# A change to a kernel

A Trainium2 kernel in raw Bass. Each change is traced through the code before it is run; then its result is given, and at the end why.

## The inputs

From the reference program:

~~~python
D_MODEL = 1024
BATCH = 1
SEQ = 256
DEPTH = 1
GLA_HEADS = 4
GLA_DK = 64
GLA_DV = 128
GLA_GATE_RANK = 16
GLA_GATE_TEMP = 16.0
GLA_CHUNK = 64
SWA_HEADS = 8
SWA_KV_HEADS = 2
SWA_HEAD_DIM = 64
SWA_WINDOW = 128
SWA_BLOCK = 128
PEER_HEADS = 8
PEER_N_KEYS = 128
PEER_N_EXPERTS = PEER_N_KEYS * PEER_N_KEYS
PEER_QUERY_DIM = 256
PEER_TOPK = 16
PEER_TOKEN_BLOCK = 128
RMS_EPS = 1e-6
GLA_QK_WIDTH = GLA_HEADS * GLA_DK
GLA_WIDTH = GLA_HEADS * GLA_DV
SWA_WIDTH = SWA_HEADS * SWA_HEAD_DIM
SWA_KV_WIDTH = SWA_KV_HEADS * SWA_HEAD_DIM
MIX_WIDTH = GLA_WIDTH + SWA_WIDTH
IN_WIDTH = 2 * GLA_QK_WIDTH + GLA_WIDTH + GLA_GATE_RANK + GLA_WIDTH + SWA_WIDTH + 2 * SWA_KV_WIDTH
DEPTH_2 = 2
N_HEADS = 8
HEAD_DIM = D_MODEL // N_HEADS
Q_LORA = 256
KV_LORA = 128
IDX_HEADS = 8
IDX_DIM = 64
IDX_TOPK_MAX = 256
N_KV_GROUPS = 2
HEADS_PER_GROUP = N_HEADS // N_KV_GROUPS
CMP_LEN = 32
CMP_STRIDE = 16
CMP_HID = 256
SLC_BLK = 64
N_SLC_MAX = 16
WIN = 512
D_FF = 4 * D_MODEL
Q_BLK = 128
def setup_inputs(seed=0):
    out = dict(first_inputs(seed))
    for name, value in second_inputs(seed + 1).items():
        if name != "x":
            out[name + "_2"] = value
    return out
def setup_inputs(seed=0):
    import zlib
    import numpy as np
    out = dict(_drawn_inputs(seed))
    spreads = {}
    factors = {'norm2_g': 3.291,
     'b_gla_alpha': 2.944,
     'gla_norm_g': 3.818,
     'swa_norm_g': 3.269,
     'g_attn_2': 2.708,
     'g_mlp_2': 15.709,
     'a_g_q_lat_2': 3.11,
     'a_g_kv_lat_2': 8.0,
     'a_g_k_idx_2': 3.164,
     'g_kv_shared_2': 200.0,
     'cmp_pos_k_2': 28.37,
     'g_final_2': 175.449,
     'cmp_pos_v_2': 64.0}
    for name, (base, spread) in spreads.items():
        noise = np.random.default_rng([zlib.crc32(name.encode()), seed]).standard_normal(out[name].shape)
        drawn = base * np.exp(spread * noise) if base else spread * noise
        out[name] = __import__('jax').numpy.asarray(drawn.astype(out[name].dtype))
    for name, factor in factors.items():
        out[name] = (out[name] * factor).astype(out[name].dtype)
    return out
~~~

## The kernel

This version passes the check below. Parts that the changes do not touch are left out, as marked.

~~~python
from contextlib import ExitStack
import concourse.bass as bass
from concourse import mybir
ALU = mybir.AluOpType
ACT = mybir.ActivationFunctionType
F32 = mybir.dt.float32
BF16 = mybir.dt.bfloat16
F32R = mybir.dt.float32r
U32 = mybir.dt.uint32
I32 = mybir.dt.int32
AX = mybir.AxisListType.X
P = 128
T = 256
TT = T // P
D = 1024
# ... lines 16 to 19 left out
GH, GK, GV, CHUNK, SUB = 4, 64, 128, 64, 16
# ... lines 21 to 24 left out
SH, SD = 8, 64
PH, NKEY, TOPK = 8, 128, 16
NH, HD = 8, 128
IH, IDIM, ITOP = 8, 64, 64
QL = 256
NB = 32
CL, CS, NCMP = 32, 16, 15
HID = 256
FF = 4096
BROW = 384
_COUNTS = [("w_in", 18), ("w_out", 8), ("peer_q", 16), ("peer_u", 128),
           ("peer_v", 128), ("a_in", 4), ("uq", 2), ("q_idx", 1), ("uk", 1), ("uv", 1), ("a_o", 8), ("mlp0", 64),
           ("kv", 8), ("kv_t", 4), ("w1k", 8), ("w1v", 8), ("w2", 1), ("b_in", 8), ("b_o", 8), ("mlp1", 64)]
SLOT, _n = {}, 0
for _name, _k in _COUNTS:
    SLOT[_name] = _n
    _n += _k
# ... lines 42 to 47 stand in the diff
for _name, _k in _USES:
    USE[_name] = _n
    _n += _k
SPLIT, _n = {}, 0
for _name, _k in _COUNTS:
    if _name in ("w_out", "peer_q", "peer_u", "peer_v", "a_o", "mlp0", "kv", "b_in", "b_o", "mlp1"):
        SPLIT[_name] = _n
        _n += _k
XSPLIT = {n: i for i, n in enumerate(["w_out", "peer", "a_o", "mlp0", "kv", "b_in", "b_o", "mlp1"])}
KV_TILES = (0, 1, 2, 3, 4, 5, 8, 9, 6, 7, 10, 11)
BODY = 8
_COLS = [("b_ada", 48), ("n1", 8), ("n2", 8), ("b_alpha", 2), ("gla_g", 4), ("swa_g", 4), ("fin", 8),
         ("attn", 16), ("mlp", 16), ("q_lat", 2), ("kv_lat", 1), ("k_idx", 1), ("kv_sh", 8), ("fin2", 8),
         ("pos_k", 32), ("pos_v", 32)]
COL, _n = {}, 0
for _name, _k in _COLS:
    COL[_name] = _n
# ... lines 65 to 75 left out
        for k in ("swa", "dsa", "nsa")}
OUTNO = []
for _u in UNITS:
    OUTNO.append((OUTNO[-1] if OUTNO else -1) + (1 if _u[4] else 0))
SEMS = """inputs_loaded consts_made casts_made c_silu ada_used chain_dve chain_act chain_pool slots_used evacs alr_psum
alr_copied z_psum squares sums roots normed la_parts ex_ready ex_done gla_ops kl_psum kl_copied gla_scores
# ... lines 82 to 88 stand in the diff
cmp_t_copied out_ready out_stored""".split()
def build(nc, xT_d, c_d, cols_d, ada_d, weights_d, small_d, alpha_d, keys_d, relb_d, onehot_d, sinks_d, out_d):
    ctx = ExitStack()
    with ctx:
        place = {"next": -(-nc.sbuf_base // 64) * 64}
        def sb(name, shape, dt=F32, offset=None):
            size = {F32: 4, F32R: 4, BF16: 2}[dt]
            for k in shape[1:]:
                size *= k
            assert offset is not None or place["next"] + size <= nc.sbuf_usable_end
            if offset is None:
                offset = place["next"]
                place["next"] += -(-size // 64) * 64
            where[name] = offset
            return nc.alloc_sbuf_tensor_at(name, shape, dt, offset=offset)
        where = {}
# ... lines 105 to 109 left out
        ring_hi = sb("ring_hi", [P, 2, D], F32R)
        big = sb("big", [P, NKEY, T])
        XT = sb("XT", [P, C, T])
        Xh, Xl = sb("Xh", [P, C, T], F32R), sb("Xl", [P, C, T], F32R)
        scr = sb("scr", [P, 2 * D])
        sq = sb("sq", [P, C, T])
        R = sb("R", [P, 3 * T])
        tk = sb("tk", [P, 2304])
        ones = sb("ones", [P, P])
        ident = sb("ident", [P, P])
        iota = sb("iota", [P, P])
        zeros = sb("zeros", [P, T], BF16)
        cols = sb("cols", [P, NCOL])
# ... lines 123 to 129 stand in the diff
        at = {"front": 0, "back": 0}
        def area(part, *dims):
            n = 1
            for d in dims:
                n *= d
            v = bigf[:, at[part]:at[part] + n]
            at[part] += -(-n // 16) * 16
            assert at[part] <= NKEY * T
            if len(dims) == 2:
                v = v.rearrange("p (a b) -> p a b", b=dims[1])
            elif len(dims) == 3:
                v = v.rearrange("p (a b c) -> p a b c", b=dims[1], c=dims[2])
# ... lines 142 to 159 stand in the diff
        qg, kg = area("front", HP, T), area("front", HP, T)
        rs = area("front", GH, T)
        qs, ks = area("front", 4, T), area("front", T)
        vg, vs = area("front", TT, GH, P), area("front", TT, P)
        zb, zab, zln, la = (area("front", HP, T) for _ in range(4))
        B = area("front", HP, T)
# ... lines 166 to 193 left out
        KV = area("back", 12, T)
# ... lines 195 to 209 left out
        HTb = area("back", C, T)
        act_h, act_l = area_r("act_h", 4, T), area_r("act_l", 4, T)
        pacc = ctx.enter_context(nc.psum_tensor("pacc", [P, C, T], F32))
        paccf = pacc[:, :, :].rearrange("p a b -> p (a b)")
# ... lines 214 to 219 stand in the diff
        def column(name, i=0):
            return cols[:, COL[name] + i:COL[name] + i + 1]
        def strided(view, dims):
            a = view.ap
            return bass.AP(tensor=view.tensor, offset=view.offset, ap=[list(a[0])] + [list(d) for d in dims])
        def spread(keys):
            a = keys.ap
            return bass.AP(tensor=keys.tensor, offset=keys.offset, ap=[list(a[0]), [1, 4], [0, P]])
        def score_psum(u):
# ... lines 229 to 234 stand in the diff
            return paccf[rows, (1024, 0)[w % 2]:(1024, 0)[w % 2] + P]
        def keys_of(u):
            return P if UNITS[u][1] == 0 else T
        def tick(g, per_round, base):
            return base if g is None else g * per_round + base
        halves = (slice(0, 512), slice(512, D))
        def split_high(act, name, k, g=None):
            n = SLOT[name] + k
            act.wait_ge(slot_full[n % RING], tick(g, BODY // RING * 16, 16 * (n // RING + 1)))
            act.wait_ge(s["slots_used"], tick(g, BODY, n - 1))
            for half in halves:
                nc.scalar.activation(ring_hi[:, n % 2, half], ring[:, n % RING, half], ACT.Copy).then_inc(s["split_hi"], 1)
        def split_low(eng, api, name, k, g=None):
            n = SLOT[name] + k
            for j, half in enumerate(halves):
                eng.wait_ge(s["split_hi"], tick(g, 2 * BODY, 2 * (SPLIT[name] + k) + j + 1))
                api.tensor_tensor(ring_lo[:, n % RING, half], ring[:, n % RING, half],
                                  ring_hi[:, n % 2, half], ALU.subtract).then_inc(s["split_lo"], 1)
        block = ctx.enter_context(nc.Block())
        @block.sync
        def _(sp):
            for k in range(RING):
                sp.dma_start(ring[:, k, :], weights_d[k, :, :]).then_inc(slot_full[k], 16)
            with sp.Fori(1, NSLOT // RING) as g:
                for k in range(RING):
                    sp.wait_ge(s["slots_used"], g * RING + (k + 1 - RING))
                    sp.dma_start(ring[:, k, :], weights_d[bass.ds(g * RING + k, 1), :, :].rearrange("a p n -> (a p) n"))\
                        .then_inc(slot_full[k], 16)
            sp.wait_ge(s["out_ready"], 1)
            sp.dma_start(out_d, sq[:, :, :].rearrange("p a b -> p (a b)")).then_inc(s["out_stored"], 16)
            sp.wait_ge(s["out_stored"], 16)
        @block.gpsimd
        def _(pool):
            n = [0]
            def step(ins):
                n[0] += 1
                ins.then_inc(s["chain_pool"], 1)
                pool.wait_ge(s["chain_pool"], n[0])
# ... lines 273 to 288 left out
            nc.gpsimd.affine_select(out=ndist, in_=ndist, compare_op=ALU.is_ge, fill=NEG, base=-1,
                                    pattern=[[1, T]], channel_multiplier=-1).then_inc(s["consts_made"], 1)
            with pool.Fori(1, MOD // ARING) as g:
                for k in range(ARING):
# ... lines 293 to 320 stand in the diff
                src = bass.AP(tensor=row_dram.tensor, offset=h * P * BROW + P - 1, ap=[[BROW - 1, P], [1, T]])
                pool.dma_start(Bt[:, h, :], src).then_inc(s["bias_loaded"], 16)
            pool.dma_start(small, small_d[:, :, 16:48]).then_inc(s["bias_loaded"], 16)
            step(nc.gpsimd.memset(cmask, 1.0))
# ... lines 325 to 344 left out
        def _(pe):
            mm = nc.tensor.matmul
            def wait_slot(n):
                pe.wait_ge(slot_full[n % RING], 16 * (n // RING + 1))
            def project(n, e, rhs):
                wait_slot(n)
                if e >= 2:
                    pe.wait_ge(s["evacs"], e - 1)
# ... lines 353 to 355 left out
                last.then_inc(s["slots_used"], 1)
            def project_tokens(n, e, lhs):
                wait_slot(n)
                pe.wait_ge(s["evacs"], e - 1)
# ... lines 360 to 363 left out
                last.then_inc(s["slots_used"], 1)
            def norm_sum(k, chunks=C):
                pe.wait_ge(s["squares"], k)
                for c in range(chunks):
                    last = mm(pn[:, 0:T], ones[:, :], sq[:, c, :], start=(c == 0), stop=(c == chunks - 1))
                last.then_inc(s["sums"], 1)
            def split_ready(name, k, half, g):
                pe.wait_ge(s["split_lo"], tick(g, 2 * BODY, 2 * (SPLIT[name] + k) + half + 1))
            def three(out, n, w, xh, xl, start, stop):
                mm(out, ring_hi[:, n % 2, w], xh, start=start, stop=False, skip_group_check=True)
                mm(out, ring_hi[:, n % 2, w], xl, start=False, stop=False, skip_group_check=True)
                return mm(out, ring_lo[:, n % RING, w], xh, start=False, stop=stop, skip_group_check=True)
            def up_slot(name, k, e, g, per_round, x=None):
                n = SLOT[name] + k
                pe.wait_ge(s["evacs"], tick(g, per_round, e - 1))
                for c in range(C):
                    if c % 4 == 0:
                        split_ready(name, k, c // 4, g)
                        if x is not None:
                            pe.wait_ge(s["x_split"], 2 * XSPLIT[x] + c // 4 + 1)
                    last = three(entry(e), n, slice(c * P, (c + 1) * P), Xh[:, c, :], Xl[:, c, :], c == 0, c == C - 1)
                last.then_inc(s["slots_used"], 1)
            def down_slot(name, k, xh, xl, g):
                n = SLOT[name] + k
                for m in range(C):
                    if m % 4 == 0:
                        split_ready(name, k, m // 4, g)
                    last = three(pacc[:, m, :], n, slice(m * P, (m + 1) * P), xh, xl, False, False)
                last.then_inc(s["slots_used"], 1)
            def attend(kind, query, keys, values, extra=None):
# ... lines 394 to 408 left out
                def products(u):
# ... lines 410 to 497 left out
            mm(pn[:, :], ones[:, :], sq[:, 2:4, :], start=True, stop=True).then_inc(s["sums"], 1)
# ... lines 499 to 516 left out
            def key_scores(i):
                pe.wait_ge(s["evacs"], USE["peer_q"] + i + 1)
                if i >= 4:
                    pe.wait_ge(s["peer_copied"], i - 3)
                for tt in range(TT):
                    last = mm(paccf[:, i % 4 * 512 + tt * P:i % 4 * 512 + (tt + 1) * P], sq[:, i % 4, tt * P:(tt + 1) * P],
                              keysT[:, (i % 2) * P:(i % 2 + 1) * P], start=True, stop=True)
                last.then_inc(s["peer_scored"], 1)
            for i in range(2 * PH):
                up_slot("peer_q", i, USE["peer_q"] + i, None, 0, "peer" if i == 0 else None)
# ... lines 527 to 533 stand in the diff
            for tt in range(TT):
                for q in range(3):
# ... lines 536 to 555 stand in the diff
                              skip_group_check=True)
                return last
            def close_acc():
                for b in range(2 * 4):
# ... lines 560 to 571 stand in the diff
            pe.wait_ge(s["normed"], NORM["attn0"])
            for i in range(4):
                project(SLOT["a_in"] + i, USE["a_in"] + i, HTb)
            pe.wait_ge(s["bias_loaded"], 16 * (NH + 1))
            for tt in range(TT):
# ... lines 577 to 579 left out
            last.then_inc(s["widx_psum"], 1)
# ... lines 581 to 584 left out
            mm(pm[:, :], ones[:, :], sq[:, 2:4, :], start=True, stop=True).then_inc(s["sums"], 1)
            pe.wait_ge(s["normed"], NORM["lat"])
            for i in range(2):
# ... lines 588 to 593 left out
                last.then_inc(s["slots_used"], 1)
            n, e = SLOT["q_idx"], USE["q_idx"]
            wait_slot(n)
            pe.wait_ge(s["evacs"], e)
# ... lines 598 to 601 left out
            last.then_inc(s["slots_used"], 1)
# ... lines 603 to 610 left out
            last.then_inc(s["slots_used"], 1)
            pe.wait_ge(s["evacs"], e + 2)
# ... lines 613 to 629 left out
            last.then_inc(s["slots_used"], 1)
            for i in range(C):
                up_slot("a_o", i, USE["a_o"] + i, None, 0, "a_o" if i == 0 else None)
            def mlp(name):
# ... lines 634 to 637 left out
                pe.wait_ge(s["x_split"], 2 * XSPLIT[name] + 2)
# ... lines 639 to 653 left out
            for kv in range(2):
                for i in range(8):
# ... lines 656 to 660 left out
                    last.then_inc(s["slots_used"], 1)
# ... lines 662 to 677 left out
            last.then_inc(s["slots_used"], 1)
# ... lines 679 to 713 left out
        def _(act):
            n = [0]
            def step(ins):
                n[0] += 1
                ins.then_inc(s["chain_act"], 1)
                act.wait_ge(s["chain_act"], n[0])
            def f(out, in_, func, **k):
                return nc.scalar.activation(out, in_, func, **k)
# ... lines 722 to 734 left out
            def attend(kind, out_of):
# ... lines 736 to 750 left out
                def outs(u):
                    if UNITS[u][5]:
                        rows, dst = out_of(u)
# ... lines 754 to 764 left out
            for dst, src in ((cs, c_d.partition_broadcast(P)), (XT[:, :, :], xT_d), (cols[:, :], cols_d), (walr, small_d[:, :, 0:16]),
                             (walpha[0:16, :], alpha_d), (keysT, keys_d), (relb[0:NB, :], relb_d),
                             (oneh[0:NB, :], onehot_d), (sinks[:, :], sinks_d.partition_broadcast(P))):
                act.dma_start(dst, src).then_inc(s["inputs_loaded"], 16)
# ... lines 769 to 772 left out
            for h in range(NH):
                act.wait_ge(s["row_psum"], h + 1)
                f(brow[:, h, :], (pm, pn)[h % 2][:, 0:BROW], ACT.Copy).then_inc(s["row_copied"], 1)
# ... lines 776 to 779 left out
            f(alr[0:16, :], pm[0:16, 0:T], ACT.Copy).then_inc(s["alr_copied"], 1)
# ... lines 781 to 787 left out
            for i in range(18):
                e = USE["w_in"] + i
                src = entry(e)
# ... lines 791 to 811 left out
            f(kp, kp, ACT.Exp, scale=inv).then_inc(s["ex_done"], 1)
            act.wait_ge(s["kl_psum"], 1)
            f(klT, paccf[:, 512:1024].rearrange("p (a b c) -> p a b c", a=HP, b=TT), ACT.Copy).then_inc(s["kl_copied"], 1)
            act.wait_ge(s["intra_psum"], 1)
            for par in range(2):
                dst = og.rearrange("p h (a b t) -> p h a b t", a=2, b=2)[:, :, :, par, :]
# ... lines 818 to 824 left out
            f(Rg[:, 512:1024], pn[:, :], ACT.Sqrt, scale=1.0 / GV, bias=eps[:, 0:1]).then_inc(s["roots"], 1)
# ... lines 826 to 841 left out
            act.wait_ge(s["x_ready"], 1)
# ... lines 843 to 847 left out
            def scores_copy(i):
                act.wait_ge(s["peer_scored"], i + 1)
                if i >= 4:
                    act.wait_ge(s["peer_read"], i - 3)
                f(scr[:, i % 4 * T:(i % 4 + 1) * T], paccf[:, i % 4 * 512:i % 4 * 512 + T], ACT.Copy)\
                    .then_inc(s["peer_copied"], 1)
            for i in range(2 * PH):
# ... lines 855 to 858 left out
                evac(SLOT["peer_q"] + i, sq[:, i % 4, :], entry(USE["peer_q"] + i))
                if i >= 2:
                    scores_copy(i - 2)
            scores_copy(2 * PH - 2)
# ... lines 863 to 882 stand in the diff
            Rl = R[:, 0:768].rearrange("p (q t) -> p q t", q=3)
            for tt in range(TT):
# ... lines 885 to 904 stand in the diff
            act.wait_ge(s["x_ready"], 3)
            squares(XT[:, :, :], sq[:, :, :])
            root(NORM["attn0"])
            for i in range(4):
                evac(SLOT["a_in"] + i, (cq[:, 0, :], cq[:, 1, :], ckv, ki)[i], entry(USE["a_in"] + i))
            act.wait_ge(s["evacs"], USE["a_in"] + 4)
# ... lines 911 to 913 left out
            act.wait_ge(s["widx_psum"], 1)
            f(wi, pm[:, 0:TT * IH].rearrange("p (a b) -> p a b", a=TT), ACT.Copy,
              scale=float(IH) ** -0.5 * float(IDIM) ** -0.5).then_inc(s["widx_copied"], 1)
            act.wait_ge(s["sums"], NORM["lat"])
            f(R[:, 0:T], pn[:, 0:T], ACT.Sqrt, scale=1.0 / QL, bias=eps[:, 0:1])
            f(R[:, T:3 * T], pm[:, :], ACT.Sqrt, scale=1.0 / P, bias=eps[:, 0:1]).then_inc(s["roots"], 1)
            for i in range(2):
                act.wait_ge(s["slots_used"], SLOT["uq"] + i + 1)
                last = f(qT[:, 4 * i:4 * i + 4, :], pacc[:, 4 * i:4 * i + 4, :], ACT.Copy)
            last.then_inc(s["q_copied"], 1)
            act.wait_ge(s["slots_used"], SLOT["q_idx"] + 1)
            for j in range(2):
                f(qi[:, 2 * j:2 * j + 2, :], pu[:, (USE["q_idx"] + j) % 2, :].rearrange("p (a b) -> p a b", a=2), ACT.Copy)\
                    .then_inc(s["evacs"], 1)
            act.wait_ge(s["ckv_psum"], 1)
            f(ckvT, pn[:, 0:T].rearrange("p (a b) -> p a b", a=TT), ACT.Copy).then_inc(s["ckv_copied"], 1)
            act.wait_ge(s["slots_used"], SLOT["uk"] + 1)
            f(qa, pacc[:, :, :], ACT.Copy, scale=float(HD) ** -0.5).then_inc(s["qabs_copied"], 1)
# ... lines 932 to 939 left out
            act.wait_ge(s["slots_used"], SLOT["uv"] + 1)
# ... lines 941 to 943 left out
            def mlp(name, x_no, tiles):
                act.wait_ge(s["x_ready"], x_no)
# ... lines 946 to 949 left out
                def hidden_tile(k, g=None):
                    j, done = k % 4, (k // BODY) * 4 + k % 4
                    act.wait_ge(s["slots_used"], tick(g, BODY, SLOT[name] + k + 1))
                    f(relu_t[:, j, :], entry(USE[name] + j), ACT.Relu).then_inc(s["evacs"], 1)
                    act.wait_ge(s["evacs"], tick(g, 4, USE[name] + done + 1))
                    f(act_t[:, j, :], relu_t[:, j, :], ACT.Square).then_inc(s["act_f32"], 1)
                    act.wait_ge(s["act_f32"], tick(g, 4, tiles + done + 1))
                    f(act_h[:, j, :], act_t[:, j, :], ACT.Copy).then_inc(s["act_hi"], 1)
# ... lines 958 to 971 left out
            act.wait_ge(s["x_ready"], 5)
# ... lines 973 to 983 left out
            for kv in range(2):
                act.wait_ge(s["slots_used"], SLOT[("w1k", "w1v")[kv]] + 8)
                f(hgelu[0:2 * NCMP, kv, :], (pm, pn)[kv][0:2 * NCMP, 0:HID], ACT.Gelu_apprx_tanh).then_inc(s["hid_gelu"], 1)
            act.wait_ge(s["hid_psum"], 1)
            f(hid.rearrange("p a b c -> p (a b) c"),
              paccf[:, 0:P].rearrange("p (a c) -> p a c", c=32)[:, :, 0:2 * NCMP], ACT.Copy).then_inc(s["hid_copied"], 1)
            act.wait_ge(s["slots_used"], SLOT["w2"] + 1)
            f(kc, pm[:, 64:64 + 2 * NCMP], ACT.Copy).then_inc(s["kc_copied"], 1)
# ... lines 992 to 998 left out
            f(gates, pm[:, 0:TT * 24].rearrange("p (a b) -> p a b", a=TT), ACT.Exp, scale=-1.0).then_inc(s["gate_exp"], 1)
# ... lines 1000 to 1002 left out
            f(pcT, pm[:, 0:T].rearrange("p (a b) -> p a b", a=TT), ACT.Copy).then_inc(s["cmp_t_copied"], 1)
# ... lines 1004 to 1015 left out
        def _(dve):
            v = nc.vector
            n = [0]
            def step(ins):
                n[0] += 1
                ins.then_inc(s["chain_dve"], 1)
                dve.wait_ge(s["chain_dve"], n[0])
# ... lines 1023 to 1120 left out
            for par in range(2):
                dst = pm_sb.rearrange("p (a b) c d -> p a b c d", b=2)[:, :, par, :, :]
# ... lines 1123 to 1141 left out
            for par in range(2):
                src = paccf[:, 512 + par * 512:1024 + par * 512].rearrange("p (a t) -> p a t", a=2)[:, :, CHUNK:T]
                dst = ogh[:, :, par, CHUNK:T]
# ... lines 1145 to 1153 left out
            v.tensor_tensor(og, og, rs, ALU.mult).then_inc(s["gla_done"], 1)
# ... lines 1155 to 1169 left out
            v.tensor_copy(stats[:, 0:1], stats[:, 0:1]).then_inc(s["normed"], 1)
            x_low("w_out", os_, 1)
            def residual(name, gate=None):
                for i in range(C):
# ... lines 1174 to 1176 left out
                    dve.wait_ge(s["slots_used"], SLOT[name] + i + 1)
                    if gate is None:
                        v.tensor_tensor(XT[:, i, :], entry(e), XT[:, i, :], ALU.add).then_inc(s["evacs"], 1)
                    else:
                        v.scalar_tensor_tensor(XT[:, i, :], entry(e), gate(i), XT[:, i, :], ALU.mult, ALU.add)\
                            .then_inc(s["evacs"], 1)
                dve.wait_ge(s["evacs"], USE[name] + C)
                v.tensor_copy(stats[:, 0:1], stats[:, 0:1]).then_inc(s["x_ready"], 1)
# ... lines 1185 to 1194 left out
            lists = tk[:, 1536:2304].rearrange("p (q a c) -> p q a c", q=3, a=TT)
            sqf = sq[:, :, :].rearrange("p a b -> p (a b)")
# ... lines 1197 to 1210 left out
            for i in range(2 * PH):
                h, half = i // 2, i % 2
                dve.wait_ge(s["peer_copied"], i + 1)
                best16([(scr[:, i % 4 * T + tt * P:i % 4 * T + (tt + 1) * P], vv[:, tt, half, h, :], iu[:, tt, half, h, :],
                         sqf[:, 1024 + tt * P:1024 + (tt + 1) * P]) for tt in range(TT)]).then_inc(s["peer_read"], 1)
                dve.wait_ge(s["peer_read"], i + 1)
            step(v.tensor_copy(tk[:, 512:1024], tk[:, 512:1024].bitcast(U32)))
            cand = scr[:, :]
            for tt in range(TT):
                a = strided(tk[:, tt * 256:tt * 256 + 1], [[16, PH], [1, 16], [0, 16]])
                b = strided(tk[:, tt * 256 + 128:tt * 256 + 129], [[16, PH], [0, 16], [1, 16]])
                step(v.tensor_tensor(cand.rearrange("p (a b c) -> p a b c", a=PH, b=16), a, b, ALU.add))
                step(best16([(cand[:, h * 256:(h + 1) * 256], gs[:, tt, h, :], ci[:, tt, h, :],
                              sqf[:, h * 256:(h + 1) * 256]) for h in range(PH)]))
            cif = tk[:, 1280:1536].bitcast(U32)
# ... lines 1226 to 1241 stand in the diff
            v.tensor_tensor(g3, g3, strided(mx[:, 0:1], [[1, 16], [0, 16]]), ALU.subtract).then_inc(s["gate_logits"], 1)
            dve.wait_ge(s["gates_exp"], 1)
            step(v.tensor_reduce(mx, g3, AX, ALU.add))
            step(v.reciprocal(mx, mx))
# ... lines 1246 to 1284 stand in the diff
                                              ALU.mult, ALU.add)
            last.then_inc(s["x_ready"], 1)
            dve.wait_ge(s["x_ready"], 2)
            scaled(XT, XT, [column("fin", c) for c in range(C)], NORM["fin"]).then_inc(s["x_ready"], 1)
            dve.wait_ge(s["x_ready"], 3)
            v.tensor_copy(stats[:, 0:1], stats[:, 0:1]).then_inc(s["normed"], 1)
# ... lines 1291 to 1299 left out
            for i in range(TT * IH):
# ... lines 1301 to 1303 left out
                if i % IH:
                    dve.wait_ge(s["rel_added"], i)
                    v.scalar_tensor_tensor(score[:, tt, 0:L], rel[:, i % 4, 0:L], wi[:, tt, h:h + 1], score[:, tt, 0:L],
                                           ALU.mult, ALU.add).then_inc(s["rel_added"], 1)
# ... lines 1308 to 1311 left out
            for r in range(ITOP // 8):
                for tt in range(TT):
                    L = (tt + 1) * P
                    src = score if r == 0 else work
                    last = v.max(top8[:, tt, :], src[:, tt, 0:L])
                step(last)
                for tt in range(TT):
                    L = (tt + 1) * P
                    src = score if r == 0 else work
# ... lines 1321 to 1327 left out
            def dsa_bias(u, S, ps):
# ... lines 1329 to 1331 left out
                v.tensor_tensor(S, S, selb[:, tt, 0:L], ALU.add).then_inc(s["att_biased"], 1)
# ... lines 1333 to 1337 left out
            def mlp_out(name, k):
# ... lines 1339 to 1341 left out
                def hidden_low(k, g=None):
                    done = (k // BODY) * 4 + k % 4 + (0 if name == "mlp0" else FF // P)
                    dve.wait_ge(s["act_hi"], tick(g, 4, done + 1))
# ... lines 1345 to 1359 left out
                dve.wait_ge(s["acc_done"], k)
                v.tensor_tensor(XT[:, :, :], pacc[:, :, :], XT[:, :, :], ALU.add).then_inc(s["x_ready"], 1)
                dve.wait_ge(s["x_ready"], 5 if name == "mlp0" else 7)
            mlp_out("mlp0", 2)
            step(scaled(HS, XT, [column("kv_sh", c) for c in range(C)], NORM["attn1"]))
            v.tensor_copy(stats[:, 0:1], stats[:, 0:1]).then_inc(s["hs_ready"], 1)
# ... lines 1366 to 1374 left out
            dve.wait_ge(s["evacs"], USE["kv"] + 4)
            for kv in range(2):
                for g in range(2):
                    src = strided(KV[:, 2 * kv + g, 0:1], [[1, CL], [CS, NCMP]])
# ... lines 1379 to 1384 left out
            for j in range(2):
                for g in range(2):
                    src = strided(hid[:, 1, j, g * NCMP:g * NCMP + 1], [[0, 4], [1, NCMP]])
# ... lines 1388 to 1434 left out
def kernel(**inputs):
# ... lines 1436 to 1446 left out
    w_out = a["w_out"][0]
    w_out = np.concatenate([w_out[:512], w_out[512:].reshape(SH, SD, D)[pair].reshape(512, D)])
# ... lines 1449 to 1502 left out
~~~

## The check

Each version is built for the chip and then run in the instruction-level simulator with its race detector on. The run must end, and the outputs must be finite and agree with the reference within bounds. A version can fail by a data race, a semaphore race, a deadlock, NaN or inf, wrong values, a read of memory that it has not written, or a refusal by the build. The simulator fills memory that was never written with NaN and refuses most reads of bytes that still belong to an earlier tile.

## Change 1, to the kernel above

~~~diff
--- before.py
+++ after.py
@@ -42,6 +42,8 @@
 NSLOT = _n
 MOD = 6 * C
 ARING = 4
+GATED_FROM = 40
+GROUPS = T // 4
 _USES = [("w_in", 18), ("w_out", 8), ("peer_q", 16), ("peer_u", 128), ("a_in", 4), ("q_idx", 2), ("a_o", 8),
          ("mlp0", 32), ("kv", 12), ("b_in", 8), ("b_o", 8), ("mlp1", 32)]
 USE, _n = {}, 0
@@ -82,7 +84,7 @@
 gla_scores_masked state_psum states_ready intra_psum inter_psum intra_copied gla_o_ready gla_done att_scored
 att_biased att_max att_exp att_normed att_transposed att_copied att_pv att_out peer_scored peer_copied
 peer_read split_hi split_lo x_hi x_split slice_hi slice_lo act_f32 act_hi gate_logits gates_exp lists_ready
-lists_psum lists_copied first_keys onehot_a onehot_b gated products combined acc_done x_ready widx_psum
+lists_psum lists_copied ones_set onehots products combined weighted acc_done x_ready widx_psum
 widx_copied rel_psum rel_relu rel_added causal_done relb_spread row_psum row_copied row_stored bias_loaded
 bias_ready q_copied qabs_copied ckv_psum ckv_copied act_tiles hs_ready windows_ready hid_gelu hid_psum
 hid_copied hid_spread kc_copied vc_ready gate_psum gate_exp cmp_psum cmp_shifted cmp_exp cmp_ready cmp_t
@@ -123,7 +125,6 @@
         mod = sb("mod", [P, 48])
         gain = sb("gain", [P, 2 * C])
         eps = sb("eps", [P, 1])
-        first = sb("first", [P, 16])
         stats = sb("stats", [P, 16])
         sinks = sb("sinks", [P, SH])
         bigf = big[:, :, :].rearrange("p a b -> p (a b)")
@@ -142,18 +143,20 @@
             elif len(dims) == 4:
                 v = v.rearrange("p (a b c d) -> p a b c d", b=dims[1], c=dims[2], d=dims[3])
             return v
+        vh = sb("vh", [P, 2, T], F32R, where["sq"])
+        vl = sb("vl", [P, 2, T], F32R, where["sq"] + 2 * T * 4)
         def area_r(name, *dims):
             n = dims[0] * dims[1]
             offset = where["big"] + 4 * at["back"]
             at["back"] += n
             return sb(name, [P, *dims], F32R, offset)[:, :, :]
         HTf = area("front", C, T)
+        keysT = area("front", 2 * P)
         brow = area("front", NH, BROW)
         early = brow.rearrange("p a b -> p (a b)")
         Rg, Psw = early[:, 0:D], early[:, D:D + 4 * 288].rearrange("p (a b) -> p a b", b=288)
         aring = area("front", ARING, D)
         cs = area("front", D)
-        keysT = area("front", 2 * P)
         walr = area("front", C, 16)
         walpha = area("front", 256)
         alr = area("front", T)
@@ -214,6 +217,7 @@
         pu = ctx.enter_context(nc.psum_tensor("pu", [P, 2, 512], F32))
         pm = ctx.enter_context(nc.psum_tensor("pm", [P, 512], F32))
         pn = ctx.enter_context(nc.psum_tensor("pn", [P, 512], F32))
+        iota_ps = paccf[:, 3 * 512:3 * 512 + P]
         row_dram = nc.dram_tensor("bias_row", (NH, P, BROW), F32, kind="Internal").ap()
         def slot(n):
             return ring[:, n % RING, :]
@@ -229,6 +233,8 @@
             return (pm[:, 0:T], pn[:, 0:T], pu[:, 0, 0:T], pu[:, 1, 0:T])[u % 4]
         def entry(e):
             return pu[:, e % 2, 0:T]
+        def slab_psum(k):
+            return (paccf[:, 0:T], paccf[:, 1024:1024 + T])[k % 2] if k < GATED_FROM + GROUPS else (pm, pn)[k % 2][:, 0:T]
         def turned_psum(u):
             return paccf[:, (512, 1536)[u % 2]:(512, 1536)[u % 2] + T]
         def out_psum(w, rows):
@@ -293,28 +299,14 @@
                     pool.wait_ge(s["ada_used"], g * ARING + (k + 1 - ARING))
                     pool.dma_start(aring[:, k, :], ada_d[bass.ds(g * ARING + k, 1), :, :].rearrange("a p n -> (a p) n"))\
                         .then_inc(ada_full[k], 16)
+            pool.wait_ge(s["x_split"], 2 * XSPLIT["w_out"] + 2)
+            nc.gpsimd.memset(big[:, GATED_FROM:NKEY, :], 1.0).then_inc(s["ones_set"], 1)
             pool.wait_ge(s["slots_used"], SLOT["peer_q"])
             for i in range(2 * PH):
                 split_low(pool, nc.gpsimd, "peer_q", i)
             with pool.Fori(0, NKEY // BODY) as g:
                 for k in range(BODY):
                     split_low(pool, nc.gpsimd, "peer_u", k, g)
-            pool.wait_ge(s["lists_copied"], 1)
-            nc.gpsimd.tensor_copy(first[:, 4:8], R[:, 4:8]).then_inc(s["first_keys"], 1)
-            nc.gpsimd.memset(first[:, 0:4], 0.0).then_inc(s["onehot_a"], 1)
-            with pool.Fori(0, T // 16) as g:
-                for q in (1, 3):
-                    pool.wait_ge(s["products"], g * 4 + q)
-                    pool.wait_ge(s["first_keys"], g * 2 + (q + 1) // 2)
-                    pool.wait_ge(s["onehot_a"], g * 2 + (q + 1) // 2)
-                    nxt = (q + 2) % 4
-                    nc.gpsimd.tensor_copy(first[:, 4 * nxt:4 * nxt + 4], R[:, bass.ds(g * 16 + (q + 2) * 4, 4)])\
-                        .then_inc(s["first_keys"], 1)
-                    for k in range(4):
-                        j = q * 4 + k
-                        last = nc.gpsimd.tensor_scalar(sq[:, j // 2, j % 2 * P:(j % 2 + 1) * P], iota[:, :],
-                                                       first[:, j:j + 1], None, ALU.is_equal)
-                    last.then_inc(s["onehot_a"], 1)
             pool.wait_ge(s["x_ready"], 2)
             pool.wait_ge(s["row_stored"], 16)
             for h in range(NH):
@@ -527,7 +519,7 @@
                 if i >= 1:
                     key_scores(i - 1)
             key_scores(2 * PH - 1)
-            with pe.Fori(0, NKEY // BODY) as g:
+            with pe.Fori(0, GATED_FROM // BODY) as g:
                 for k in range(BODY):
                     up_slot("peer_u", k, USE["peer_u"] + k, g, BODY)
             pe.wait_ge(s["lists_ready"], 1)
@@ -536,20 +528,20 @@
                     bank = (pm, pn)[tt]
                     last = nc.tensor.transpose(bank[:, q * P:(q + 1) * P], tk[:, 1536 + (q * TT + tt) * P:
                                                1536 + (q * TT + tt + 1) * P], ident[:, :])
-                    if tt == 1 and q < 2:
-                        last.then_inc(s["products"], 1)
             last.then_inc(s["lists_psum"], 1)
-            with pe.Fori(0, T // 16) as g:
-                for q in range(4):
-                    if q % 2:
-                        pe.wait_ge(s["onehot_a"], g * 2 + (q + 3) // 2)
-                    pe.wait_ge(s["gated"], g * 4 + (q + 1))
-                    pe.wait_ge(s["combined"], g * 4 + (q + 1))
-                    for k in range(4):
-                        j = q * 4 + k
-                        last = mm((pm, pn)[q % 2][:, k * P:(k + 1) * P], sq[:, j // 2, j % 2 * P:(j % 2 + 1) * P],
+            with pe.Fori(GATED_FROM // BODY, (GATED_FROM + GROUPS) // BODY) as g:
+                for k in range(BODY):
+                    up_slot("peer_u", k, USE["peer_u"] + k, g, BODY)
+                    pe.wait_ge(s["onehots"], tick(g, BODY, k - GATED_FROM + 1))
+                    pe.wait_ge(s["combined"], tick(g, BODY, k - GATED_FROM + 1))
+                    for i in range(4):
+                        j = k % 4 * 4 + i
+                        last = mm((pm, pn)[k % 2][:, i * P:(i + 1) * P], sq[:, j // 2, j % 2 * P:(j % 2 + 1) * P],
                                   scr[:, j * P:(j + 1) * P], start=True, stop=True)
                     last.then_inc(s["products"], 1)
+            with pe.Fori((GATED_FROM + GROUPS) // BODY, NKEY // BODY) as g:
+                for k in range(BODY):
+                    up_slot("peer_u", k, USE["peer_u"] + k, g, BODY)
             def open_acc():
                 for b in range(2 * 4):
                     last = mm(paccf[:, b * T:(b + 1) * T], zeros[:, 0:P], zeros[:, :], start=(b % 2 == 0), stop=False,
@@ -560,12 +552,13 @@
                     last = mm(paccf[:, b * T:(b + 1) * T], zeros[:, 0:P], zeros[:, :], start=False, stop=True,
                               skip_group_check=True)
                 last.then_inc(s["acc_done"], 1)
-            pe.wait_ge(s["combined"], T // 4 + 2)
+            pe.wait_ge(s["combined"], GROUPS + 2)
+            pe.wait_ge(s["weighted"], GROUPS + 2)
             open_acc()
             with pe.Fori(0, NKEY // BODY) as g:
                 for k in range(BODY):
                     pe.wait_ge(s["slice_lo"], g * BODY + (k + 1))
-                    down_slot("peer_v", k, Xh[:, k % 2, :], Xl[:, k % 2, :], g)
+                    down_slot("peer_v", k, vh[:, k % 2, :], vl[:, k % 2, :], g)
             close_acc()
             norm_sum(NORM["fin"])
             norm_sum(NORM["attn0"])
@@ -863,20 +856,22 @@
             scores_copy(2 * PH - 1)
             act.wait_ge(s["row_stored"], 16)
             def expert_tile(k, g=None):
-                n = SLOT["peer_u"] + k
-                act.wait_ge(s["slots_used"], tick(g, BODY, n + 1))
+                act.wait_ge(s["slots_used"], tick(g, BODY, SLOT["peer_u"] + k + 1))
                 dst = big[:, k, :] if g is None else big[:, bass.ds(g * BODY + k, 1), :]
                 f(dst, entry(USE["peer_u"] + k), ACT.Gelu).then_inc(s["evacs"], 1)
+            def gated_tile(k, place, g=None):
+                act.wait_ge(s["slots_used"], tick(g, BODY, SLOT["peer_u"] + k + 1))
+                act.wait_ge(s["weighted"], tick(g, BODY, k - GATED_FROM + 1))
+                f(place, entry(USE["peer_u"] + k), ACT.Gelu).then_inc(s["evacs"], 1)
+            def value_slice(k, g=None):
+                src = big[:, k, :] if g is None else big[:, bass.ds(g * BODY + k, 1), :]
+                f(vh[:, k % 2, :], src, ACT.Copy).then_inc(s["slice_hi"], 1)
             split_high(act, "peer_u", 0)
             split_high(act, "peer_u", 1)
-            with act.Fori(0, NKEY // BODY - 1) as g:
+            with act.Fori(0, GATED_FROM // BODY) as g:
                 for k in range(BODY):
                     split_high(act, "peer_u", k + 2, g)
                     expert_tile(k, g)
-            for k in range(NKEY - BODY, NKEY):
-                if k + 2 < NKEY:
-                    split_high(act, "peer_u", k + 2)
-                expert_tile(k)
             act.wait_ge(s["gate_logits"], 1)
             f(tk[:, 1024:1280], tk[:, 1024:1280], ACT.Exp).then_inc(s["gates_exp"], 1)
             act.wait_ge(s["lists_psum"], 1)
@@ -885,20 +880,26 @@
                 last = f(Rl[:, :, tt * P:(tt + 1) * P],
                          (pm, pn)[tt][:, 0:3 * P].rearrange("p (q t) -> p q t", q=3), ACT.Copy)
             last.then_inc(s["lists_copied"], 1)
-            act.wait_ge(s["lists_copied"], 1)
-            with act.Fori(0, T // 16) as g:
-                for q in range(4):
-                    act.wait_ge(s["onehot_b"], g * 4 + (q + 1))
-                    for k in range(4):
-                        j = q * 4 + k
-                        last = f(scr[:, j * P:(j + 1) * P], scr[:, j * P:(j + 1) * P], ACT.Copy,
-                                 scale=R[:, bass.ds(g * 16 + (j + 2 * T), 1)])
-                    last.then_inc(s["gated"], 1)
-            act.wait_ge(s["combined"], T // 4 + 2)
-            with act.Fori(0, NKEY // BODY) as g:
+            with act.Fori(GATED_FROM // BODY, (GATED_FROM + GROUPS) // BODY) as g:
                 for k in range(BODY):
-                    split_high(act, "peer_v", k, g)
-                    f(Xh[:, k % 2, :], big[:, bass.ds(g * BODY + k, 1), :], ACT.Copy).then_inc(s["slice_hi"], 1)
+                    split_high(act, "peer_u", k + 2, g)
+                    gated_tile(k, slab_psum(k), g)
+            act.wait_ge(s["combined"], GROUPS + 2)
+            for k in range(GATED_FROM + GROUPS, NKEY):
+                if k + 2 < NKEY:
+                    split_high(act, "peer_u", k + 2)
+                else:
+                    value_slice(k + 2 - NKEY)
+                    split_high(act, "peer_v", k + 2 - NKEY)
+                gated_tile(k, slab_psum(k))
+            act.wait_ge(s["weighted"], NKEY - GATED_FROM + 2)
+            with act.Fori(0, NKEY // BODY - 1) as g:
+                for k in range(BODY):
+                    split_high(act, "peer_v", k + 2, g)
+                    value_slice(k + 2, g)
+            for k in range(NKEY - BODY, NKEY - 2):
+                split_high(act, "peer_v", k + 2)
+                value_slice(k + 2)
             act.wait_ge(s["x_ready"], 2)
             squares(XT[:, :, :], sq[:, :, :])
             root(NORM["fin"])
@@ -1226,16 +1227,20 @@
             step(v.tensor_scalar(tk[:, 0:256].bitcast(U32), cif, 4, None, ALU.logical_shift_right))
             step(v.tensor_scalar(tk[:, 256:512].bitcast(U32), cif, 15, None, ALU.bitwise_and))
             step(v.tensor_copy(tk[:, 0:512], tk[:, 0:512].bitcast(U32)))
+            step(v.tensor_copy(iota_ps, iota[:, :]))
             for q in range(2):
                 for tt in range(TT):
-                    oh = sqf.rearrange("p (a b) -> p a b", b=16)
-                    p_b = strided(tk[:, q * 256 + tt * P:q * 256 + tt * P + 1], [[1, P], [0, 16]])
-                    it = strided(iota[:, 0:1], [[0, P], [1, 16]])
-                    step(v.tensor_tensor(oh, p_b, it, ALU.is_equal))
-                    key = strided(tk[:, 512 + tt * 256 + q * 128:513 + tt * 256 + q * 128], [[16, PH], [0, 16], [1, 16]])
-                    oh4 = sqf.rearrange("p (a b c) -> p a b c", a=PH, b=16)
-                    step(v.tensor_tensor(oh4, oh4, key, ALU.mult))
-                    step(v.tensor_reduce(lists[:, q, tt, :], oh, AX, ALU.add))
+                    for h in range(0, PH, 4):
+                        oh = paccf[:, 0:1024].rearrange("p (a b) -> p a b", b=16)
+                        r0 = q * 256 + tt * P + h * 16
+                        p_b = strided(tk[:, r0:r0 + 1], [[1, 64], [0, 16]])
+                        it = strided(iota_ps[:, 0:1], [[0, 64], [1, 16]])
+                        step(v.tensor_tensor(oh, p_b, it, ALU.is_equal))
+                        k0 = 512 + tt * 256 + q * 128 + h * 16
+                        key = strided(tk[:, k0:k0 + 1], [[16, 4], [0, 16], [1, 16]])
+                        oh4 = paccf[:, 0:1024].rearrange("p (a b c) -> p a b c", a=4, b=16)
+                        step(v.tensor_tensor(oh4, oh4, key, ALU.mult))
+                        step(v.tensor_reduce(lists[:, q, tt, h * 16:(h + 4) * 16], oh, AX, ALU.add))
             g3 = tk[:, 1024:1280].rearrange("p (a b) -> p a b", b=16)
             mx = scr[:, 0:16]
             step(v.tensor_copy(mx, strided(tk[:, 1024:1025], [[16, TT * PH]])))
@@ -1246,39 +1251,67 @@
             v.tensor_tensor(lists[:, 2, :, :].rearrange("p a (h k) -> p (a h) k", k=16), g3,
                             strided(mx[:, 0:1], [[1, 16], [0, 16]]), ALU.mult).then_inc(s["lists_ready"], 1)
             dve.wait_ge(s["lists_copied"], 1)
-            def onehot_b(q, g=None):
-                if q % 2 == 0:
-                    keys = R[:, q * 4:q * 4 + 4] if g is None else R[:, bass.ds(g * 16 + q * 4, 4)]
-                    v.tensor_tensor(sq[:, q % 4 * 2:q % 4 * 2 + 2, :].rearrange("p a (b n) -> p (a b) n", b=2),
-                                    strided(iota[:, 0:1], [[0, 4], [1, P]]), spread(keys), ALU.is_equal)
-                r0 = T + q * 4
-                keys = R[:, r0:r0 + 4] if g is None else R[:, bass.ds(g * 16 + r0, 4)]
-                dst = scr[:, q % 4 * 512:(q % 4 + 1) * 512].rearrange("p (a b) -> p a b", a=4)
-                v.tensor_tensor(dst, strided(iota[:, 0:1], [[0, 4], [1, P]]), spread(keys), ALU.is_equal)\
-                    .then_inc(s["onehot_b"], 1)
-            def combine(q, g=None):
-                dve.wait_ge(s["products"], tick(g, 4, q + 3))
-                w = (big[:, :, q * 4:q * 4 + 4] if g is None else big[:, :, bass.ds(g * 16 + q * 4, 4)])
-                w = w.rearrange("p e t -> p t e")
-                v.tensor_tensor(w, (pm, pn)[q % 2][:, :].rearrange("p (t e) -> p t e", t=4), w, ALU.mult)\
+            def listed(q, j, g, n=4):
+                r0 = q * T + 4 * j
+                return R[:, r0:r0 + n] if g is None else R[:, bass.ds(g * 4 * BODY + (r0 - 4 * GATED_FROM), n)]
+            def first_keys(j, g=None):
+                v.tensor_tensor(sq[:, j % 4 * 2:j % 4 * 2 + 2, :].rearrange("p a (b n) -> p (a b) n", b=2),
+                                strided(iota_ps[:, 0:1], [[0, 4], [1, P]]), spread(listed(0, j, g)), ALU.is_equal)
+            def second_keys(j, g=None):
+                for i in range(4):
+                    last = v.tensor_scalar(scr[:, (j % 4 * 4 + i) * P:(j % 4 * 4 + i + 1) * P], iota_ps,
+                                           listed(1, j, g, 4)[:, i:i + 1], listed(2, j, g, 4)[:, i:i + 1],
+                                           ALU.is_equal, ALU.mult)
+                last.then_inc(s["onehots"], 1)
+            def combine(j, g=None):
+                dve.wait_ge(s["products"], tick(g, BODY, j + 1 - (GATED_FROM if g is not None else 0)))
+                w = big[:, :, j * 4:j * 4 + 4] if g is None else big[:, :, bass.ds(g * 4 * BODY + (4 * j - 4 * GATED_FROM), 4)]
+                dve.wait_ge(s["weighted"], tick(g, BODY, j + 2 - (GATED_FROM if g is not None else 0)))
+                v.tensor_tensor(w, (pm, pn)[j % 2][:, :].rearrange("p (t e) -> p e t", t=4), w, ALU.mult)\
                     .then_inc(s["combined"], 1)
+            def weigh(k, place, g=None):
+                dve.wait_ge(s["evacs"], tick(g, BODY, USE["peer_u"] + k + 1))
+                w = big[:, k, :] if g is None else big[:, bass.ds(g * BODY + k, 1), :].rearrange("p a b -> p (a b)")
+                v.tensor_tensor(w, place, w, ALU.mult).then_inc(s["weighted"], 1)
+            def slice_low(k, g=None):
+                dve.wait_ge(s["slice_hi"], tick(g, BODY, k + 1))
+                src = big[:, k, :] if g is None else big[:, bass.ds(g * BODY + k, 1), :].rearrange("p a b -> p (a b)")
+                v.tensor_tensor(vl[:, k % 2, :], src, vh[:, k % 2, :], ALU.subtract).then_inc(s["slice_lo"], 1)
             v.tensor_copy(stats[:, 0:1], stats[:, 0:1]).then_inc(s["combined"], 2)
-            onehot_b(0)
-            onehot_b(1)
-            with dve.Fori(0, T // 16 - 1) as g:
-                for q in range(4):
-                    onehot_b(q + 2, g)
-                    combine(q, g)
-            for q in range(T // 4 - 4, T // 4):
-                if q + 2 < T // 4:
-                    onehot_b(q + 2)
-                combine(q)
-            with dve.Fori(0, NKEY // BODY) as g:
+            v.tensor_copy(stats[:, 1:2], stats[:, 1:2]).then_inc(s["weighted"], 2)
+            dve.wait_ge(s["ones_set"], 1)
+            first_keys(0)
+            second_keys(0)
+            first_keys(1)
+            second_keys(1)
+            with dve.Fori(GATED_FROM // BODY, (GATED_FROM + GROUPS) // BODY - 1) as g:
                 for k in range(BODY):
-                    split_low(dve, v, "peer_v", k, g)
-                    dve.wait_ge(s["slice_hi"], g * BODY + (k + 1))
-                    v.tensor_tensor(Xl[:, k % 2, :], big[:, bass.ds(g * BODY + k, 1), :].rearrange("p a b -> p (a b)"),
-                                    Xh[:, k % 2, :], ALU.subtract).then_inc(s["slice_lo"], 1)
+                    combine(k, g)
+                    first_keys(k + 2, g)
+                    dve.wait_ge(s["combined"], tick(g, BODY, k - GATED_FROM + 3))
+                    weigh(k, slab_psum(k), g)
+                    second_keys(k + 2, g)
+            for j in range(GROUPS - BODY, GROUPS):
+                combine(j)
+                if j + 2 < GROUPS:
+                    first_keys(j + 2)
+                dve.wait_ge(s["combined"], j + 3)
+                weigh(GATED_FROM + j, slab_psum(GATED_FROM + j))
+                if j + 2 < GROUPS:
+                    second_keys(j + 2)
+            for k in range(GATED_FROM + GROUPS, NKEY):
+                if k + 2 >= NKEY:
+                    slice_low(k + 2 - NKEY)
+                    split_low(dve, v, "peer_v", k + 2 - NKEY)
+                weigh(k, slab_psum(k))
+            dve.wait_ge(s["weighted"], NKEY - GATED_FROM + 2)
+            with dve.Fori(0, NKEY // BODY - 1) as g:
+                for k in range(BODY):
+                    split_low(dve, v, "peer_v", k + 2, g)
+                    slice_low(k + 2, g)
+            for k in range(NKEY - BODY, NKEY - 2):
+                split_low(dve, v, "peer_v", k + 2)
+                slice_low(k + 2)
             dve.wait_ge(s["acc_done"], 1)
             for i in range(C):
                 last = v.scalar_tensor_tensor(XT[:, i, :], pacc[:, i, :], mod[:, 40 + i:41 + i], XT[:, i, :],
~~~

### Trace

1. The diff in order.
- Constants: `GATED_FROM = 40`, `GROUPS = 64`.
- Semaphores: `first_keys`, `onehot_a`, `onehot_b` and `gated` go; `ones_set`, `onehots` and `weighted` come.
- `first` goes. `vh`, `vl` are laid over `sq` chunks 0-1 and 2-3. `keysT` moves to just after `HTf`.
- `iota_ps` is pacc bank 3; `slab_psum` is pacc bank 0/2, then `pm`/`pn` from k = 104.
- Pool: memset of `big` rows 40-127 to 1.0; the one-hot work is removed.
- PE: peer_u is cut into 40, 64 (with products) and 24 slots; the accumulation reads `vh`/`vl`.
- ACT: `expert_tile` for 0-39, `gated_tile` for 40-127, `value_slice` and the peer_v high splits begin at k = 126.
- DVE: list extraction through pacc banks 0-1; `first_keys`, `second_keys`, `combine`, `weigh`; peer_v low splits begin at k = 126.

2. Does the memset hit live data? `HTf` takes floats 0-2047, `keysT` 2048-2303, `brow` 2304-5375, `aring` 5376-9471 and `cs` 9472-10495. Row 40 begins at float 10240. `keysT`, needed until the last key score, is in row 8, so the move protects it. `brow` ends in row 20. The memset waits for `x_split` 2, which follows `x_low("w_out", os_, 1)`, so both mixed halves are in Xh/Xl. The printed users above row 40 are inputs of that result. The lines of the remaining areas are left out.

3. Is each product right? Rows 40-127 start at one. `combine(j)` multiplies four token columns of every row by the routing weight; `weigh(k)` multiplies one row by its gelu. Multiplication commutes, so each element ends as weight times gelu. First trip, g=5, k=0: products ≥ 40+1-40 = 1, weighted ≥ 2, columns 160-160 = 0. Middle, g=8, k=3: j=27, products ≥ 28, columns 108-111. Last, j=63: products ≥ 64, weighted ≥ 65, columns 252-255. The waits order `combine` and `weigh` over `big`: `weigh` waits for combined j+3, and the next `combine` for the count after that `weigh`. Rows 0-39 precede `lists_copied` on ACT. This closes.

4. Can one-hot buffers be overwritten under PE? Group j+2 overwrites slot (j+2)%4, last read by group j-2. `combine(j)` has already waited for products j+1, so that read is over. PE waits for onehots j+1; `second_keys(j)` increments once, behind `first_keys(j)`. Last: onehots 64. Products j+2 overwrite `pm` or `pn` only after combined ≥ j+3, which includes `combine(j)`. This closes.

5. PSUM banks and operands. `combine` and `weigh` take one PSUM tensor and one SBUF tensor; `first_keys` takes PSUM iota and SBUF keys; in `oh4` only `oh4` is PSUM. This respects the single PSUM tensor input that the Trainium skill's PSUM page allows a VectorE instruction. All PSUM writes are fp32. ACT fills bank 0 or 2 for k after weighted ≥ k-39, which includes `weigh(k-2)`. Bank 3 holds iota, used by DVE alone; it is written after the `peer_copied` 16 wait. At k=104 ACT has waited for combined 66, so `pm`/`pn` are free. `open_acc` waits for combined 66 and weighted 66, so `weigh(103)` has read the last pacc slab and the last iota read is behind it. No collision.

6. Does the gated pipeline stall? For k=42, ACT needs weighted 3, from `weigh(40)`. That needs evacs of 40 and `combine(0)`, which needs product 0, which needs onehots 1 and combined 1: both preset. PE slot 43 needs splits issued by ACT at trip 41. For j=2, `second_keys(2)` follows `weigh(40)`. No cycle. At k=126 `value_slice(0)` needs nothing pending, and `split_high("peer_v", 0)` waits for slot 126, which PE can finish after evacuation of 124. No deadlock.

7. Does `vh` clobber `sq`? The first write follows combined 66, so every product has read `sq`. Later, `value_slice(k+2)` sits behind `split_high("peer_v", k+2)`, which waits for slot k consumed. `slice_low` follows `slice_hi`. This closes.

8. Who increments `split_lo` at the handover? Pool runs `split_low(pool, nc.gpsimd, "peer_u", k, g)` up to slot 127. DVE now runs `split_low(dve, v, "peer_v", k + 2 - NKEY)` at k=126, with `.then_inc(s["split_lo"], 1)` on the same counter. Let S = SPLIT["peer_u"]; SPLIT["peer_v"] = S+128. Pool's final two increments take the counter to 2(S+127)+1 and 2(S+127)+2. PE's `split_ready` for slot 127 waits for exactly those values.

9. Is Pool's slot 127 ordered before DVE's peer_v 0? DVE waits for split_hi ≥ 2(S+128)+1. ACT makes that increment in trip 126 after `slots_used` ≥ SLOT["peer_u"]+127, that is, PE done with slot 126. Slot 126 needs Pool's low splits only to 2(S+126)+2. ACT's high split of 127, in trip 125, enables Pool but does not wait for it. DVE's other waits are slice_hi 1, which is ACT only, and the evacs of 125 through `weigh(125)`, which reach PE slot 125. `weigh(126)` comes after the split in DVE order, and would not include Pool's 127 either. No chain includes Pool's slot 127.

10. What follows? With the counter at 2(S+126)+2, Pool may still be subtracting slot 127 while DVE increments for peer_v 0. PE's wait for 2(S+127)+1 is then met by DVE's increment, though `ring_lo` for slot 127 is unwritten by Pool. Pool usually has a lead of about one tile, so the values may come out right, but two unordered engines can meet the same wait. The old code started the peer_v splits only after `lists_copied`, behind all peer_u tiles. The handover into peer_q keeps its guard, `pool.wait_ge(s["slots_used"], SLOT["peer_q"])`; the new handover has none.

11. Remaining shared counters: `slice_hi` has one writer (ACT), as do `weighted` and `combined` (DVE) and `products` (PE) in this phase. `split_hi` stays on ACT in slot order. Peer_v slots 2 onwards follow weighted 90, thus evacs of 127, thus Pool's last split; only peer_v 0 is exposed for certain. Peer_v 1 at k=127 follows PE slot 127, whose intended wait is the compromised one.

12. Weighing: arithmetic, banks, buffers and progress close. The one fault is the `split_lo` handover at k=126, present in the ordering on every schedule even where timing hides it. A race detector should meet it as a semaphore race; a read of `ring_lo` before Pool's write is the possible consequence and ranks second. The forecast is a semaphore race.

Verdict before the run: it fails with a semaphore race (chance of passing: 12 in 100).

### Result

The version failed with a semaphore race.

~~~text
SemaphoreRace: DVE (I-8736) increments semaphore 145:split_lo from 304 to 305 and is not ordered after PE (I-2489)'s wait for it >= 303, which can be met by Pool (I-340) (incremented it to 303) and also by this update: on hardware the wait may pass after either.
~~~

## Trying a fix

Steps 8 to 10 found this. With `SPLIT["peer_v"]` at 152, Pool's two increments for peer_u slot 127 end at 303 and 304, PE's wait is for 303, and DVE's 305 opens peer_v 0. DVE must first wait for `split_lo` 304.

~~~diff
--- before.py
+++ after.py
@@ -1303,4 +1303,5 @@
                 if k + 2 >= NKEY:
                     slice_low(k + 2 - NKEY)
+                    dve.wait_ge(s["split_lo"], 2 * SPLIT["peer_v"])
                     split_low(dve, v, "peer_v", k + 2 - NKEY)
                 weigh(k, slab_psum(k))
~~~

DVE's first increment now comes after both of Pool's for slot 127, the ones that PE's waits count. No cycle arises: ACT splits slot 127 high in trip 125 ahead of its gelu, and Pool needs only that. At k=127 the count is already met. The main risk is a second fault in the `peer_v` tail or the reused `sq` bytes, hidden so far; the printed waits there appear to close. Chance of passing: 86 in 100.

The patched version passed the check.

The run confirms that the wait for `split_lo` 304 closes the handover; the patched version was not run on a chip. It cures the fault and keeps the early start of peer_v. It gives up the overlap of DVE's first peer_v low split, and of the `weigh(126)` behind it, with Pool's split of slot 127. "DVE must first wait" is too strong: separate counters for Pool and DVE, with their own bases in `split_ready`, are another place to mend.

## Why change 1 failed

The rule comes from the message: "on hardware the wait may pass after either". An increment that a wait does not count is safe when ordered after the wait, or after the increments that the wait counted; here it was ordered after neither. Before the change, `lists_copied` and the combines put DVE's first peer_v split behind every peer_u tile. By the code's order a chip could compute wrong values when Pool is late; this was not run.

The trace in hindsight. The forecast of a semaphore race was right and by the real cause. Steps 8 to 10 decided it.

Step 6 is false in "onehots 1 and combined 1: both preset". Only `combined` is preset, to 2; onehots 1 is earned by `second_keys(0)` before the loop. No cycle follows from this.

Step 11 is false in "thus Pool's last split". The evacs of 127 rest on PE's waits for slot 127, which the two increments of DVE for peer_v 0 could meet, so weighted 90 did not put the later peer_v slots behind Pool's last split. With the added wait it does.

Step 10's "Pool usually has a lead of about one tile" is a guess about timing. Step 2 rests on left-out lines for the areas above row 40. The patched version, which differs only by one wait of DVE, settles for the simulator the doubts on the memset, banks and progress. The `ring_lo` hazard ranked second was a consequence; with that wait, PE's counts for slot 127 can be met only by Pool's own splits.

To carry over. When a change starts one engine's share of a counted pipeline before another engine has finished its own, check that the first increment of the newcomer is ordered after the last wait meant for the other, or after the increments that this wait counts; otherwise make the newcomer wait for one of the two, or give each engine its own semaphore and base count.
